# A change to a kernel

A Trainium2 kernel in Tile for eight cores. Each change is traced through the code before it is run; then its result is given, and at the end why.

## The inputs

From the reference program:

~~~python
D_MODEL = 1024
BATCH = 1
SEQ = 256
DEPTH = 1
CHUNK = 64
Q_BLOCK = 128
RWKV_WIDTH = D_MODEL // 2
RWKV_HEAD = 64
RWKV_HEADS = RWKV_WIDTH // RWKV_HEAD
DECAY_LORA = 64
AAA_LORA = 64
GATE_LORA = 128
DIFF_WIDTH = D_MODEL - RWKV_WIDTH
DIFF_HEAD = 64
DIFF_HEADS = DIFF_WIDTH // (2 * DIFF_HEAD)
MEM_LEN = 256
XATTN_HEADS = 4
XATTN_HEAD = D_MODEL // XATTN_HEADS
N_EXPERTS = 32
TOP_K = 4
D_FF = D_MODEL
SWIGLU_LIMIT = 7.0
SWIGLU_ALPHA = 1.702
MOE_BLOCK = 256
NORM_EPS = 1e-5
GN_EPS = 64e-5
RWKV_COL_SIZES = (RWKV_WIDTH, RWKV_WIDTH, RWKV_WIDTH, DECAY_LORA, AAA_LORA, GATE_LORA)
SHIFT_COLS = sum(RWKV_COL_SIZES)
IN_COLS = SHIFT_COLS + 3 * DIFF_WIDTH
kernel_name = "hybrid_rwkv7_diffattn_moe_block"
~~~

The reference program's inputs, by name, type and shape, before any split over the cores:

~~~text
x: bfloat16 [1, 256, 1024]
mem: bfloat16 [1, 256, 1024]
norm1_g: bfloat16 [1, 1024]
w_in: bfloat16 [1, 1024, 3328]
mu_shift: bfloat16 [1, 1792]
w0: bfloat16 [1, 512]
w2: bfloat16 [1, 64, 512]
a0: bfloat16 [1, 512]
a2: bfloat16 [1, 64, 512]
g2: bfloat16 [1, 128, 512]
k_k: bfloat16 [1, 512]
k_a: bfloat16 [1, 512]
r_k: bfloat16 [1, 8, 64]
lnx_g: bfloat16 [1, 512]
lnx_b: bfloat16 [1, 512]
lam_q1: bfloat16 [1, 64]
lam_k1: bfloat16 [1, 64]
lam_q2: bfloat16 [1, 64]
lam_k2: bfloat16 [1, 64]
subln_g: bfloat16 [1, 128]
w_out: bfloat16 [1, 1024, 1024]
norm2_g: bfloat16 [1, 1024]
mem_norm_g: bfloat16 [1, 1024]
wq_x: bfloat16 [1, 1024, 1024]
wkv_x: bfloat16 [1, 1024, 2048]
wo_x: bfloat16 [1, 1024, 1024]
norm3_g: bfloat16 [1, 1024]
router_w: bfloat16 [1, 1024, 32]
router_b: bfloat16 [1, 32]
moe_w1: bfloat16 [1, 32, 1024, 2048]
moe_b1: bfloat16 [1, 32, 2048]
moe_w2: bfloat16 [1, 32, 1024, 1024]
moe_b2: bfloat16 [1, 32, 1024]
final_g: bfloat16 [1024]
~~~

## The kernel

This version passes the check below. Parts that the changes do not touch are left out, as marked.

~~~python
import math
import ml_dtypes
import numpy as np
import concourse.bass as bass
from concourse import mybir
F32 = mybir.dt.float32
BF = mybir.dt.bfloat16
F16 = mybir.dt.float16
FR = mybir.dt.float32r
ACT = mybir.ActivationFunctionType
ALU = mybir.AluOpType
AX = mybir.AxisListType
G8 = [list(range(8))]
C3 = ("core_a", "core_b", "hbm")
KAP = math.exp(-0.5)
CAP = 64
def input_shard_spec():
    return {
        "w2": (None, None, C3),
        "a2": (None, None, C3),
        "g2": (None, None, C3),
        "w0": (None, C3),
# ... lines 23 to 34 left out
def const_table():
    cols, off = [], {}
    def add(name, a):
        a = np.asarray(a, np.float32)
        full = np.zeros((128, a.shape[1]), np.float32)
        full[: a.shape[0]] = a
        off[name] = (sum(c.shape[1] for c in cols), a.shape[1])
        cols.append(full)
    i = np.arange(128)
    r, c = i[:, None], i[None, :]
    same = lambda n: (r // n) == (c // n)
# ... lines 46 to 71 left out
    add("iota", np.tile(np.where(np.arange(64) < CAP, np.arange(64) + 1, -1000)[None, :], (128, 1)))
# ... lines 73 to 78 left out
def kernel(tc, ins, outs):
    nc = tc.nc
    out = outs[0]
    V, S, P, T = nc.vector, nc.scalar, nc.gpsimd, nc.tensor
# ... lines 83 to 90 left out
    idram = nc.inline_tensor(np.concatenate([eye, dup], 1).astype(np.float16), name="itab")
    nsp = coff["split"]
    with (
        tc.tile_pool(name="keep", bufs=1) as kp,
        tc.tile_pool(name="w", bufs=4) as wp,
        tc.tile_pool(name="psA", bufs=5, space=bass.MemoryType.PSUM) as psA,
        tc.tile_pool(name="psB", bufs=3, space=bass.MemoryType.PSUM) as psB,
    ):
        def pa(shape=(128, 512), dt=F32, name="pa"):
            return psA.tile(list(shape), dt, name=name, tag="pa")
        def pb(shape=(128, 512), dt=F32, name="pb"):
            return psB.tile(list(shape), dt, name=name, tag="pb")
        kp0 = kp
        cstB = kp.tile([128, ctab.shape[1] - nsp], BF, name="cstB")
        def C(name, p0=0, p1=128):
            o, w = coff[name]
            return cstA[p0:p1, o : o + w] if o < nsp else cstB[p0:p1, o - nsp : o - nsp + w]
        pool_p1 = tc.tile_pool(name="p1", bufs=1)
        p1 = pool_p1.__enter__()
        cstA = p1.tile([128, nsp], BF, name="cstA")
        lda, ldp = nc.scalar.dma_start, nc.gpsimd.dma_start
        chain = []
        def gate(d, src):
            tc.add_manual_dep(
                d.ins, src.ins.name,
                mybir.DependencyInfo(mybir.DependencyClass.Sync, mybir.DependencyReason.DATA), reason="issue order",
            )
        def ld(depth=4, /, **kw):
            d = nc.sync.dma_start(**kw)
            if len(chain) >= depth:
                gate(d, chain[-depth])
            chain.append(d)
            return d
        lds = nc.sync.dma_start
        onef = kp.tile([128, 128], F32, name="onef")
        V.memset(onef[:], 1.0)
        warm = kp.tile([1, 1], F32, name="warm")
        V.memset(warm[:], 0.0)
        S.activation(warm[:], warm[:], ACT.Exp)
        xt = kp.tile([128, 2, 1024], BF, name="xt")
        x = ins["x"]
        itab = kp.tile([128, 256], F16, name="itab_s")
        i16 = itab[:, 0:128]
        g1b = p1.tile([128, 1024], BF, name="g1b", tag="gain")
# ... lines 135 to 139 left out
        wA = p1.tile([128, 8, 832], BF, name="wA")
        pid2 = pid_sp // 2
        def ldw(dst, n, src, depth=4):
            ld(depth, out=wA[:, :, dst : dst + n], in_=win[:, :, bass.ds(src, n)])
# ... lines 144 to 148 left out
        lora = p1.tile([128, 2, 64], BF, name="lora")
        colb = kp.tile([128, 12], BF, name="colb")
        colc = kp.tile([128, 2], BF, name="colc")
# ... lines 152 to 169 left out
        g2w = p1.tile([128, 64], BF, name="g2w")
        ldp(out=colc[:, 0:1], in_=col(mu[1664:1792]))
        ldp(out=g2w[:], in_=ins["g2"][0])
        lamt = p1.tile([128, 4, 64], BF, name="lamt")
# ... lines 174 to 177 left out
        pool_pm = tc.tile_pool(name="pm", bufs=1, side="right")
        pm = pool_pm.__enter__()
        memt = pm.tile([128, 2, 1024], BF, name="memt")
        ld(out=memt[:], in_=ins["mem"][0].rearrange("(b p) f -> p b f", p=128))
        gmb = pm.tile([128, 1024], BF, name="gmb")
        ld(out=gmb[:], in_=ins["mem_norm_g"][0:1, :].partition_broadcast(128)[:, 0, :])
        wkv = ins["wkv_x"][0].rearrange("(k p) f -> p k f", p=128)
        wk = pm.tile([128, 8, 256], BF, name="wk")
        wv = pm.tile([128, 8, 256], BF, name="wv")
        ld(out=wk[:], in_=wkv[:, :, bass.ds(pid2 * 256, 256)])
        ld(out=wv[:], in_=wkv[:, :, bass.ds(pid2 * 256 + 1024, 256)])
        wout = p1.tile([128, 1024], BF, name="wout")
        ld(out=wout[0:64, :], in_=ins["w_out"][0, bass.ds(pid_sp * 64, 64), :])
        ld(out=wout[64:128, :], in_=ins["w_out"][0, bass.ds(pid_sp * 64 + 512, 64), :])
        wo = pm.tile([128, 2, 512], BF, name="wo")
        ld(out=wo[:], in_=ins["wo_x"][0].rearrange("(k p) f -> p k f", p=128))
        wq = kp.tile([128, 8, 256], BF, name="wq")
        ld(out=wq[:], in_=ins["wq_x"][0].rearrange("(k p) f -> p k f", p=128))
        g4 = pm.tile([4, 3, 256], BF, name="g4")
        for i, v in enumerate([ins["norm2_g"][0], ins["norm3_g"][0], ins["final_g"][:]]):
            lds(out=g4[:, i, :], in_=v.rearrange("(j f) -> j f", j=4))
        rw = kp.tile([128, 8, 32], BF, name="rw")
        lds(out=rw[:], in_=ins["router_w"][0].rearrange("(k p) f -> p k f", p=128))
        rbb = kp.tile([128, 32], BF, name="rbb")
        lds(out=rbb[:], in_=ins["router_b"][0:1, :].partition_broadcast(128)[:, 0, :])
        b1t = kp.tile([4, 2048], BF, name="b1t")
        lds(out=b1t[:], in_=ins["moe_b1"][0])
        b2t = kp.tile([32, 1024], BF, name="b2t")
# ... lines 206 to 208 left out
        def unit_tile(pool, key, tag):
            e, kind = key
            wunits[key] = pool.tile([128, 8, 1024], BF, name=f"wu{e}{kind}", tag=tag)
        def load_pieces(key, qs):
            e, kind = key
            t = wunits[key]
            src = {"g": w1d[e, :, 0:1024], "l": w1d[e, :, 1024:2048], "w": w2d[e]}[kind]
            src = src.rearrange("(k p) f -> p k f", p=128)
            for q in qs:
                if kind == "w":
                    ks, cs = slice(2 * (q % 4), 2 * (q % 4) + 2), slice(512 * (q // 4), 512 * (q // 4) + 512)
                else:
                    ks, cs = slice(q, q + 1), slice(0, 1024)
                ld(4, out=t[:, ks, cs], in_=src[:, ks, cs])
        def load_unit(pool, key, tag):
            unit_tile(pool, key, tag)
            load_pieces(key, range(8))
# ... lines 226 to 232 left out
        def rsqrt(out, xin, n, eps=None, floor=None):
            rsn[0] += 1
            nm = f"rq{rsn[0]}"
            ta = kp.tile([128, n], F32, name=nm + "a")
            tb = kp.tile([128, n], F32, name=nm + "b")
            tp = kp.tile([128, n], F32, name=nm + "p")
            tx = kp.tile([128, n], F32, name=nm + "x")
# ... lines 240 to 258 left out
        def bc3(ap, n):
            return ap.rearrange("p (o f) -> p o f", o=1).to_broadcast([128, n, 128])
        def stats_T(src, gain, dst, off, nm, mul, p1, after=None):
            ss = p1.tile([128, 2], F32, name=nm + "ss")
            rs = p1.tile([128, 2], F32, name=nm + "rs")
            dg = p1.tile([128, 2, 128], F32, name=nm + "dg", tag="dg")
            xgs = []
            for b in range(2):
                xg = p1.tile([128, 1024], F16, name=nm + f"xg{b}", tag=f"xg{b}")
                mul.tensor_tensor(xg[:], src[:, b, :], gain[:], op=ALU.mult)
                xgs.append(xg)
            for b in range(2):
                xg = xgs[b]
                sq = p1.tile([128, 1024], BF, name=nm + "sq", tag="nsq")
# ... lines 273 to 285 left out
            def bcast():
                ps = pb((128, 256), name=nm + "rb")
                T.matmul(ps[:], lhsT=onef[:], rhs=dg[:].rearrange("p a t -> p (a t)"), start=True, stop=True)
                return ps
            return rs, bcast
        xT1 = p1.tile([128, 8, 257], F16, name="xT1")
        V.memset(xT1[:, :, 0:1], 0.0)
        xrs, xrb = stats_T(xt, g1b, xT1, 1, "x", V, p1)
        def proj2m(c0s, name):
            ps = pa((128, len(c0s), 129), name=name)
            for i, c0 in enumerate(c0s):
                for k in range(8):
                    for h in range(2):
                        T.matmul(
                            ps[64 * h : 64 * h + 64, i, :], lhsT=wA[:, k, c0 : c0 + 64],
                            rhs=xT1[:, k, 128 * h : 128 * h + 129],
                            start=(k == 0), stop=(k == 7), tile_position=(0, 64 * h), skip_group_check=True,
                        )
            return ps
        def proj2e(ps, name):
            n = ps.shape[1]
            t = p1.tile([128, n, 129], F32, name=name + "t")
            V.tensor_tensor(
                t[:], ps[:], rsH[:].rearrange("p (o f) -> p o f", o=1).to_broadcast([128, n, 129]), op=ALU.mult
            )
            return t
        def shift(t, i, m, name):
            a = p1.tile([128, 128], F32, name=name + "a", tag="sha", bufs=2)
            o = p1.tile([128, 128], F16, name=name)
            S.activation(a[:], t[:, i, 1:129], ACT.Copy, scale=omu[:, m : m + 1])
            V.scalar_tensor_tensor(o[:], t[:, i, 0:128], cf[:, m : m + 1], a[:], op0=ALU.mult, op1=ALU.add)
            return o
# ... lines 318 to 325 left out
        rsF = p1.tile([128, 257], F32, name="rsF")
        V.memset(rsF[:, 0:1], 0.0)
        rsH = p1.tile([128, 129], F32, name="rsH")
# ... lines 329 to 331 left out
        cf = kp.tile([128, 12], F32, name="cf")
        V.tensor_copy(cf[:], pdup[:])
        omu = kp.tile([128, 5], F32, name="omu")
        V.tensor_scalar(omu[:], cf[:, 0:5], -1.0, 1.0, op0=ALU.mult, op1=ALU.add)
        half = kp.tile([128, 2], F32, name="half")
        V.tensor_scalar(half[:], cf[:, 5:7], 0.5, None, op0=ALU.mult)
        omka = kp.tile([128, 1], F32, name="omka")
        V.tensor_scalar(omka[:], cf[:, 8:9], -1.0, 1.0, op0=ALU.mult, op1=ALU.add)
        blk = kp.tile([128, 2], FR, name="blk")
# ... lines 341 to 343 left out
        sqk = p1.tile([128, 128], FR, name="sqk")
# ... lines 345 to 348 left out
        thw = p1.tile([128, 128], F16, name="thw")
# ... lines 350 to 360 left out
        inv = p1.tile([128, 2], F32, name="inv")
        rsqrt(inv[:], pss[:], 2, floor=1e-24)
        dgk = p1.tile([128, 2, 128], F32, name="dgk", tag="dg")
# ... lines 364 to 374 left out
        sg = p1.tile([128, 2, 128], F32, name="sg")
# ... lines 376 to 379 left out
        sc = p1.tile([128, 2, 128], F32, name="sc")
        V.tensor_tensor_scan(sc[:, 0, :], C("reset"), sig, 0.0, op0=ALU.mult, op1=ALU.add)
        V.tensor_tensor(sc[:, 1, :], sc[:, 0, :], sig, op=ALU.subtract)
        ep = p1.tile([128, 2, 128], F32, name="ep")
        en = p1.tile([128, 128], F32, name="en")
        S.activation(en[:], sc[:, 0, :], ACT.Exp, scale=KAP)
        S.activation(ep[:], sc[:], ACT.Exp, scale=-KAP)
        k2 = p1.tile([128, 128], F32, name="k2")
        V.tensor_scalar(k2[:], a_, cf[:, 8:9], omka[:], op0=ALU.mult, op1=ALU.add)
        V.tensor_tensor(k2[:], k2[:], k_[:], op=ALU.mult)
        KR = p1.tile([128, 2, 128], FR, name="KR")
        Kh = p1.tile([128, 128], FR, name="Kh")
        V.tensor_tensor(Kh[:], k2[:], en[:], op=ALU.mult)
        V.tensor_tensor(KR[:, 1, :], r_[:], ep[:, 0, :], op=ALU.mult)
        kap = p1.tile([128, 128], F32, name="kap")
        V.scalar_tensor_tensor(kap[:], k_[:], cf[:, 7:8], pinv[:], op0=ALU.mult, op1=ALU.mult)
        V.tensor_tensor(KR[:, 0, :], kap[:], ep[:, 1, :], op=ALU.mult)
        bb = p1.tile([128, 128], F32, name="bb")
        V.tensor_tensor(bb[:], kap[:], a_, op=ALU.mult)
        Bh = p1.tile([128, 128], FR, name="Bh")
        V.tensor_tensor(Bh[:], bb[:], en[:], op=ALU.mult)
        F4 = p1.tile([128, 3, 128], F16, name="F4")
# ... lines 402 to 406 left out
        gm = p1.tile([128, 2, 4, 128], F16, name="gm")
        N_ = p1.tile([128, 2, 2, 128], F16, name="N1", tag="NN", bufs=2)
        B1 = p1.tile([128, 2, 128], F16, name="B1")
        B2 = p1.tile([128, 2, 128], F16, name="B2")
# ... lines 411 to 426 left out
        Tc = p1.tile([128, 2, 2, 128], F16, name="T1", tag="TT", bufs=2)
        fl3 = lambda t: t[:].rearrange("p a b t -> p (a b) t")
        V.tensor_tensor(fl3(Tc), fl3(N_), bc3(i16, 4), op=ALU.add)
# ... lines 430 to 442 left out
        tk = p1.tile([128, 4, 2, 64], F16, name="tk")
        S.copy(tk[:].rearrange("p q j t -> p q (j t)"), ptk[:])
        tz = p1.tile([128, 2, 2, 64], F16, name="tz")
# ... lines 446 to 448 left out
        RH = p1.tile([128, 2, 2, 64], F16, name="RH")
# ... lines 450 to 454 left out
        def l2(t, a):
            return t[:, a].rearrange("p b t -> p (b t)")
        for lev in range(3):
# ... lines 458 to 462 left out
            Nn = p1.tile([128, 2, 2, 128], F16, name=f"N{2 << lev}", tag="NN", bufs=2)
            V.tensor_copy(Nn[:, 0], pu[:])
            S.copy(Nn[:, 1], pl[:])
            N_ = Nn
# ... lines 467 to 472 left out
            Tn = p1.tile([128, 2, 2, 128], F16, name=f"T{2 << lev}", tag="TT", bufs=2)
# ... lines 474 to 476 left out
        for lev, Bm in enumerate((B1, B2)):
# ... lines 478 to 480 left out
            Pm = p1.tile([128, 2, 128], F16, name=f"Pm{lev}")
            V.tensor_scalar(Pm[:, 0, :], pp[:, 0, :], -1.0, None, op0=ALU.mult)
            S.activation(Pm[:, 1, :], pp[:, 1, :], ACT.Copy, scale=-1.0)
            Tn = p1.tile([128, 2, 2, 128], F16, name=f"Tm{lev}", tag="TT", bufs=2)
# ... lines 485 to 501 left out
        nWG = p1.tile([128, 2, 2, 64], F16, name="nWG")
# ... lines 503 to 509 left out
        CT = {}
# ... lines 511 to 517 left out
        ctt = p1.tile([128, 64], F16, name="ctt")
        H = [None] * 4
        for c in range(3):
# ... lines 521 to 540 left out
            Hn = p1.tile([128, 64], F16, name=f"H{c + 1}")
            V.tensor_copy(Hn[o, :], ph[o, :])
            H[c + 1] = Hn[o, :]
        QT = p1.tile([128, 128], F16, name="QT")
        V.tensor_tensor(QT[:], pq[:], KR[:, 1, :], op=ALU.add)
        rkb = p1.tile([128, 128], FR, name="rkb")
# ... lines 547 to 549 left out
        bon = p1.tile([128, 2], F32, name="bon")
        V.tensor_copy(bon[:], pbon[:])
        bvt = p1.tile([128, 2, 64], F16, name="bvt")
# ... lines 553 to 559 left out
        qz = p1.tile([128, 2, 256], F16, name="qz")
        V.memset(qz[0:64, 1, :], 0.0)
        V.memset(qz[64:128, 0, :], 0.0)
        kd = p1.tile([128, 256], F16, name="kd")
        def proj(c0, m, name):
            ps = pb((128, 256), name=name)
            for k in range(8):
                T.matmul(ps[0:m, :], lhsT=wA[:, k, c0 : c0 + m], rhs=xT1[:, k, 1:257], start=(k == 0), stop=(k == 7))
            return ps
# ... lines 569 to 573 left out
        gdt = p1.tile([128, 257], F32, name="gdt")
        V.tensor_tensor(gdt[:], pgd[:], rsF[:], op=ALU.mult)
        gdm = kp.tile([128, 2], F32, name="gdm")
        gate(V.tensor_copy(gdm[:, 0:1], colc[:, 0:1]), plw_i)
        gate(V.tensor_scalar(gdm[:, 1:2], colc[:, 0:1], -1.0, 1.0, op0=ALU.mult, op1=ALU.add), plw_i)
        sln = kp.tile([128, 1], F32, name="sln")
        gate(V.tensor_scalar(sln[64:128, :], colc[64:128, 1:2], 0.8, None, op0=ALU.mult), gram_inst)
        gda = p1.tile([128, 256], F32, name="gda")
        P.tensor_scalar(gda[:], gdt[:, 1:257], gdm[:, 1:2], None, op0=ALU.mult)
        V.scalar_tensor_tensor(gda[:], gdt[:, 0:256], gdm[:, 0:1], gda[:], op0=ALU.mult, op1=ALU.add)
        sgd = p1.tile([128, 256], F16, name="sgd")
# ... lines 585 to 588 left out
        gg = p1.tile([64, 256], F32, name="gg")
        S.copy(gg[:], pgg[0:64, :])
        yT = p1.tile([128, 256], F16, name="yT")
        mv = p1.tile([128, 2, 2], F32, name="mv")
        pys = []
        for j in range(2):
# ... lines 595 to 606 left out
            st = p1.tile([128, 6], F32, name=f"st{j}")
            V.bn_stats(st[:], py[:])
            V.bn_aggr(mv[:, j, :], st[:])
        rsy = p1.tile([128, 2], F32, name="rsy")
        rsqrt(rsy[:], mv[:, :, 1], 2, eps=64e-5)
        pyT = pa((64, 2, 256), F16, name="pyT")
        for j in range(2):
            yn = p1.tile([128, 64], F16, name=f"yn{j}")
# ... lines 615 to 617 left out
        o1 = p1.tile([64, 256], F32, name="o1")
# ... lines 619 to 621 left out
        vd = p1.tile([128, 2, 128], F16, name="vd")
# ... lines 623 to 631 left out
        lp = p1.tile([128, 2, 64], F32, name="lp")
        lv = lamt[:].rearrange("p (a b) f -> p a b f", b=2)
        gate(V.tensor_tensor(lp[:], lv[:, :, 0, :], lv[:, :, 1, :], op=ALU.mult), gram_inst)
        ls = p1.tile([128, 2], F32, name="ls")
        V.tensor_reduce(ls[:], lp[:], axis=AX.X, op=ALU.add)
        S.activation(ls[:], ls[:], ACT.Exp)
        nlam = p1.tile([128, 1], F32, name="nlam")
# ... lines 639 to 641 left out
        dsc = p1.tile([128, 2, 2], F32, name="dsc")
        V.tensor_scalar(dsc[:, 0, :], xrs[:], 0.125, None, op0=ALU.mult)
        V.tensor_scalar(dsc[:, 1, :], xrs[:], -0.125, None, op0=ALU.mult)
        oss = p1.tile([128, 2], F32, name="oss")
        ors = p1.tile([128, 2], F32, name="ors")
        ods, pscs = [], []
        pidh_v = pid_v % 2
        for i in range(2):
            nk = 128 * (i + 1)
            psc = pb((128, 2, 256), name="psc")
            for c in range(2):
                if i == 1:
                    T.matmul(
                        psc[:, c, 0:128], lhsT=qz[:, c, 128:256], rhs=kd[:, 0:128],
                        start=True, stop=True, skip_group_check=True,
                    )
                T.matmul(
                    psc[:, c, nk - 128 : nk], lhsT=qz[:, c, 128 * i : 128 * i + 128], rhs=kd[:, nk - 128 : nk],
                    start=True, stop=False, skip_group_check=True,
                )
                T.matmul(
                    psc[:, c, nk - 128 : nk], lhsT=um[0:1, 0:128], rhs=um[0:1, 128:256],
                    start=False, stop=True, skip_group_check=True,
                )
            pscs.append(psc)
        for i in range(2):
            nk = 128 * (i + 1)
            psc = pscs[i]
            mx = p1.tile([128, 2], F32, name=f"mx{i}")
            V.tensor_reduce(mx[:], psc[:, :, 0:nk], axis=AX.X, op=ALU.max)
            V.tensor_scalar(mx[:], mx[:], dsc[:, 1, i : i + 1], None, op0=ALU.mult)
            pe = p1.tile([128, 2, 256], F16, name=f"pe{i}")
            sm = p1.tile([128, 2], F32, name=f"sm{i}")
            for c in range(2):
                S.activation(
                    pe[:, c, 0:nk], psc[:, c, 0:nk], ACT.Exp, bias=mx[:, c : c + 1], scale=dsc[:, 0, i : i + 1],
                    accum_out=sm[:, c : c + 1],
                )
            V.reciprocal(sm[:], sm[:])
            V.tensor_tensor(sm[:, 1:2], sm[:, 1:2], nlam[:], op=ALU.mult)
            at = p1.tile([128, 256], F16, name=f"at{i}")
# ... lines 683 to 685 left out
            )
            pat = pb((128, 256), F16, name="pat")
            for kt in range(i + 1):
                T.transpose(pat[:, 128 * kt : 128 * kt + 128], at[:, 128 * kt : 128 * kt + 128], i16)
            aT = p1.tile([128, 256], F16, name=f"aT{i}")
            S.copy(aT[:, 0:nk], pat[:, 0:nk])
            po = pb((128, 128), name="po")
            for kt in range(i + 1):
                T.matmul(
                    po[:], lhsT=aT[:, 128 * kt : 128 * kt + 128], rhs=vd[:, kt, :], start=(kt == 0), stop=(kt == i)
                )
            od = p1.tile([128, 128], F32, name=f"od{i}")
            V.tensor_copy(od[:], po[:])
            osq = p1.tile([128, 128], F16, name=f"osq{i}")
            S.activation(osq[:], po[:], ACT.Square, scale=128.0**-0.5, accum_out=oss[:, i : i + 1])
            ods.append(od)
        rsqrt(ors[:], oss[:], 2, eps=1e-5)
        pot = pb((128, 256), F16, name="pot")
        for i in range(2):
            on = p1.tile([128, 64], F16, name=f"on{i}")
            V.tensor_scalar(on[:], ods[i][:, bass.ds(pidh_v * 64, 64)], ors[:, i : i + 1], None, op0=ALU.mult)
            T.transpose(pot[64:128, 128 * i : 128 * i + 128], on[:], i16)
        V.tensor_scalar(yT[64:128, :], pot[64:128, :], sln[64:128, :], None, op0=ALU.mult)
        own = kp.tile([128, 1], F32, name="own")
        oo = coff["own"][0]
        gate(V.tensor_copy(own[:], cstB[:, bass.ds(pid_v + oo - nsp, 1)]), kd_inst)
        sx = kp.tile([128, 2, 32], BF, name="sx")
        for b in range(2):
            V.tensor_scalar(sx[:, b, :], C(f"sum{b}"), own[:], None, op0=ALU.mult)
        s1 = kp.tile([128, 2, 1024], F16, name="s1")
        for b in range(2):
            for hf in range(2):
# ... lines 718 to 721 left out
                )
                (S.copy if hf else V.tensor_copy)(s1[:, b, 512 * hf : 512 * hf + 512], ps[:])
                out_i = oi
        gj = kp0.tile([128, 3, 256], BF, name="gj")
        for i in range(3):
            ps = pb((128, 256), name="pgj")
            gate(T.matmul(ps[:], lhsT=C("jrep", 0, 4), rhs=g4[:, i, :], start=True, stop=True), out_i)
            S.copy(gj[:, i, :], ps[:])
        memT = pm.tile([128, 8, 256], F16, name="memT")
        mrs, mrb = stats_T(memt, gmb, memT, 0, "m", P, pm, out_i)
        rsM = pm.tile([128, 256], F32, name="rsM")
        S.copy(rsM[:], mrb()[:])
        pool_p1.__exit__(None, None, None)
        h2 = kp.tile([128, 256], F32, name="h2")
        r3 = kp.tile([128, 8, 256], F16, name="r3")
        lg = kp.tile([128, 33], F32, name="lg")
        P.memset(lg[:], 0.0)
        lgr = kp.tile([128, 8, 33], F32, name="lgr")
        pool_w2 = tc.tile_pool(name="w2p", bufs=3, reuse_waits="tile")
        wp2 = pool_w2.__enter__()
        pool_p2 = tc.tile_pool(name="p2", bufs=1, reuse_waits="tile")
        kp = pool_p2.__enter__()
        r1 = kp.tile([128, 2, 1024], F16, name="r1")
        def alltoall(dst, src):
            fl = lambda t: (t if isinstance(t, bass.AP) else t[:]).rearrange("p b f -> p (b f)")
            with tc.collective(replica_groups=G8, shared_outs=[fl(dst)], sems=1) as cc:
                (recv,) = cc.sems
                inc = cc.remote_dma_broadcast_einops(
                    fl(dst), fl(src), remote_sem=recv, rearrange="R (S p) f -> S (R p) f"
                )
                cc.wait_inc(recv, inc, acquire=[fl(dst)])
                return cc.last_trigger
# ... lines 754 to 756 left out
        def row_rs(hsrc, nm):
            sq = p2.tile([128, 256], BF, name=nm + "sq")
            ssf = p2.tile([128, 1], F32, name=nm + "ss")
            S.activation(sq[:], hsrc[:], ACT.Square, accum_out=ssf[:])
            return rs_from(ssf, nm)
        def rs_from(ssf, nm):
            rs = p2.tile([128, 1], F32, name=nm + "rs")
            ps = pa((128, 1), name=nm + "ps")
            T.matmul(ps[:], lhsT=bjf[:], rhs=ssf[:], start=True, stop=True)
            rsqrt(rs[:], ps[:], 1, eps=1e-5)
            return rs
        bjf = kp0.tile([128, 128], F32, name="bjf")
        P.tensor_copy(bjf[:], C("bj"))
        def warm_pe(n, after, w=512):
            pw_ = pb((128, 512), name="pwarm")
            for i in range(n):
                m = T.matmul(pw_[:, 0:w], lhsT=i16, rhs=wunits[(0, "g")][:, 0, 0:w], start=True, stop=True)
                if i == 0:
                    gate(m, after)
        ph1_i = [None]
        def sum4(recv, pieces, extra=()):
            ps = pa((128, 256), name="psum4")
            for n, rh in enumerate(extra):
                T.matmul(ps[:], lhsT=i16, rhs=rh, start=(n == 0), stop=False, skip_group_check=True)
            for j in range(4):
                o = ps[32 * j : 32 * j + 32, :]
                mm = [(lh, rh) for lh, rh in pieces(j)]
                for n, (lh, rh) in enumerate(mm):
                    ph1_i[0] = T.matmul(o, lhsT=lh, rhs=rh, start=(n == 0 and not extra), stop=(n == len(mm) - 1), tile_position=(0, 32 * j), skip_group_check=True)
            return ps
        ph1 = sum4(
            r1,
            lambda j: [(sx[:, b, :], xt[:, b, 256 * j : 256 * j + 256]) for b in range(2)]
            + [(C(f"sum{b}"), r1[:, b, 256 * j : 256 * j + 256]) for b in range(2)],
        )
        h1n = kp.tile([128, 256], F16, name="h1n")
        V.tensor_tensor(h1n[:], ph1[:], gj[:, 0, :], op=ALU.mult)
        h1 = kp.tile([128, 256], F32, name="h1")
        S.copy(h1[:], ph1[:])
        def rowT(src, nm):
            ps = pa((128, 2, 128), F16, name=nm + "p")
            for k in range(2):
                T.transpose(ps[:, k, :], src[:, 128 * k : 128 * k + 128], i16)
            t = kp.tile([128, 2, 128], F16, name=nm)
            V.tensor_copy(t[:], ps[:])
            return t
        hT = rowT(h1n, "hT")
        HT = kp.tile([128, 8, 2, 4, 32], F16, name="HT")
        htf = HT[:].rearrange("p r k j t -> p r (k j t)")
        rs2 = row_rs(h1, "n2")
        rsx = kp.tile([128, 8, 1], F32, name="rsx")
# ... lines 808 to 818 left out
        kmT = kp0.tile([128, 2, 256], F16, name="kmT")
        vmT = pm.tile([128, 2, 256], F16, name="vmT")
        def mem_kv():
            for wt, dst in ((wk, kmT), (wv, vmT)):
                for d in range(2):
                    ps = pb((128, 256), name="pkv")
                    for k in range(8):
                        ki = T.matmul(
                            ps[:], lhsT=wt[:, k, 128 * d : 128 * d + 128], rhs=memT[:, k, :], start=(k == 0), stop=(k == 7)
                        )
                        if k == 0:
                            gate(ki, ph1_i[0])
                    if dst is kmT:
                        V.tensor_tensor(dst[:, d, :], ps[:], rsM[:], op=ALU.mult)
                    else:
                        S.copy(dst[:, d, :], ps[:])
        mem_kv()
        vp = kp0.tile([128, 2, 512], F16, name="vp")
        for kt in range(2):
            ps = pb((128, 512), name="pvp")
            for d in range(2):
                T.matmul(
# ... lines 841 to 844 left out
        pool_w3 = tc.tile_pool(name="w3", bufs=2, side="right", reuse_waits="tile")
        wp3 = pool_w3.__enter__()
        rsq_ = kp.tile([128, 2, 2], F32, name="rsq_")
        V.tensor_scalar(rsq_[:, 0, :], rsx[:, 0:2, 0], 0.0625, None, op0=ALU.mult)
        V.tensor_scalar(rsq_[:, 1, :], rsx[:, 0:2, 0], -0.0625, None, op0=ALU.mult)
        qT = kp.tile([128, 2, 256], F16, name="qT")
        for d in range(2):
            ps = pa((128, 256), name="pqx")
            for k in range(8):
# ... lines 854 to 858 left out
                )
            (S.copy if d else V.tensor_copy)(qT[:, d, :], ps[:])
        xm = kp.tile([128, 2], F32, name="xm")
        xe = kp.tile([128, 2, 256], F16, name="xe")
        xsum = kp.tile([128, 2], F32, name="xsum")
        xT = kp.tile([128, 2, 2, 128], F16, name="xT")
        s2 = kp.tile([128, 2, 512], F16, name="s2")
        r2 = kp.tile([128, 2, 512], F16, name="r2")
        pxss = []
        for b in range(2):
            pxs = pa((128, 256), name=f"pxs{b}")
            for d in range(2):
                px_i = T.matmul(
                    pxs[:], lhsT=qT[:, d, 128 * b : 128 * b + 128], rhs=kmT[:, d, :], start=(d == 0), stop=(d == 1)
                )
            pxss.append(pxs)
        warm_pe(10, px_i, 128)
        for b in range(2):
            bs = slice(b, b + 1)
            V.tensor_reduce(xm[:, bs], pxss[b][:], axis=AX.X, op=ALU.max)
            V.tensor_tensor(xm[:, bs], xm[:, bs], rsq_[:, 1, bs], op=ALU.mult)
            S.activation(
                xe[:, b, :], pxss[b][:], ACT.Exp, bias=xm[:, bs], scale=rsq_[:, 0, bs], accum_out=xsum[:, bs]
            )
            pxt = pb((128, 2, 128), F16, name="pxt")
            for kt in range(2):
                T.transpose(pxt[:, kt, :], xe[:, b, 128 * kt : 128 * kt + 128], i16)
            V.tensor_copy(xT[:, b], pxt[:])
            V.reciprocal(xsum[:, bs], xsum[:, bs])
# ... lines 888 to 897 left out
        h1h = kp.tile([128, 256], F16, name="h1h")
        P.tensor_copy(h1h[:], h1[:])
        h1l = kp.tile([128, 256], F16, name="h1l")
# ... lines 901 to 906 left out
        h2g = kp.tile([128, 256], F16, name="h2g")
        V.tensor_tensor(h2g[:], ph2[:], gj[:, 1, :], op=ALU.mult)
        rs3 = row_rs(ph2, "n3")
        xT3 = rowT(h2g, "xT3")
        S.copy(h2[:], ph2[:])
        rows = "R (i p) f -> S (R p) i f"
        plg = pb((128, 32), name="plg")
        R = slice(0, 32)
        for k in range(8):
# ... lines 916 to 925 left out
        mo = kp.tile([32, 8], F32, name="mo")
        V.max(mo[:], lg[R, 0:32])
        nmo = kp.tile([32, 1], F32, name="nmo")
        V.tensor_scalar(nmo[:], mo[:, 0:1], -1.0, None, op0=ALU.mult)
        ego = kp.tile([32, 32], F32, name="ego")
        S.activation(ego[:], lg[R, 0:32], ACT.Exp, bias=nmo[:])
        gso = kp.tile([32, 1], F32, name="gso")
        V.scalar_tensor_tensor(
            ego[:], lg[R, 0:32], mo[:, 3:4], ego[:], op0=ALU.is_ge, op1=ALU.mult, accum_out=gso[:]
        )
        V.reciprocal(gso[:], gso[:])
        g16 = kp.tile([32, 32], F16, name="g16")
        V.tensor_scalar(g16[:], ego[:], gso[:], None, op0=ALU.mult)
        pgo = pb((32, 32), F16, name="pgo")
        T.transpose(pgo[:], g16[:], itab[0:32, 0:32])
        gT = kp0.tile([32, 32], F16, name="gT")
        V.tensor_copy(gT[:], pgo[:])
        pool_p2.__exit__(None, None, None)
        kp = kp0
        with tc.tile_pool(name="m", bufs=1, reuse_waits="tile") as mp:
            p2 = kp = mp
# ... lines 947 to 954 left out
            def bias(es, kind):
                co = 0 if kind == "g" else 1024
                tl = [pa((128, 512), name="phh") for _ in range(2)]
                for hf in range(2):
                    for ei, e in enumerate(es):
                        T.matmul(
                            tl[hf][64 * ei : 64 * ei + 64, :], lhsT=e4[:, e, :],
                            rhs=b1t[:, co + 512 * hf : co + 512 * hf + 512],
                            start=True, stop=False, skip_group_check=True, tile_position=(0, 64 * ei),
                        )
                return tl
            tl0 = [bias((0, 1), kind) for kind in ("g", "l")]
            m8 = mp.tile([128, 2, 8], F32, name="m8")
# ... lines 968 to 970 left out
            mk = mp.tile([128, 2, 4], BF, name="mk")
            V.tensor_tensor(mk[:], lo, m8[:, :, 3:4].to_broadcast([128, 2, 4]), op=ALU.is_ge)
            ppos = pb((128, 2, 4), name="ppos")
            T.matmul(ppos[:, 0, :], lhsT=C("triu"), rhs=mk[:, 0, :], start=True, stop=True, skip_group_check=True)
            T.matmul(ppos[:, 1, :], lhsT=C("triu"), rhs=mk[:, 1, :], start=True, stop=False, skip_group_check=True)
            T.matmul(ppos[:, 1, :], lhsT=C("ones"), rhs=mk[:, 0, :], start=False, stop=True, skip_group_check=True)
            cnt = mp.tile([128, 1], mybir.dt.int32, name="cnt")
            posm = mp.tile([128, 8], F32, name="posm")
# ... lines 979 to 984 left out
            sel01 = mp.tile([128, 8, 64], BF, name="sel01")
            sel = mp.tile([128, 8, 64], F16, name="sel")
            def make_sel(pos):
                V.tensor_tensor(
                    sel01[:],
                    iota.rearrange("p (o f) -> p o f", o=1).to_broadcast([128, 8, 64]),
                    pos[:].rearrange("p (e o) -> p e o", o=1).to_broadcast([128, 8, 64]),
                    op=ALU.is_equal,
                )
                for b in range(2):
                    V.tensor_scalar(
                        sel[:, 4 * b : 4 * b + 4, :], sel01[:, 4 * b : 4 * b + 4, :], lgr[:, b, 32:33], None, op0=ALU.mult
                    )
            make_sel(posm)
            xg = mp.tile([128, 8, 256], F16, name="xg")
            sel2 = sel[:].rearrange("p (b e) f -> p b (e f)", b=2)
            def gather():
                for q in range(4):
                    ps = pb((128, 2, 256), name="pxg")
                    for bk in range(2):
                        for b in range(2):
                            T.matmul(
                                ps[:, bk, :], lhsT=r3[:, 2 * q + b, 128 * bk : 128 * bk + 128], rhs=sel2[:, b, :],
                                start=(b == 0), stop=(b == 1),
                            )
                    (S.copy if q % 2 else V.tensor_copy)(xg[:, 2 * q : 2 * q + 2, :], ps[:])
            gather()
            eo = mp.tile([128, 2, 8], F32, name="eo")
            nm8 = mp.tile([128, 2], F32, name="nm8")
            V.tensor_scalar(nm8[:], m8[:, :, 0], -1.0, None, op0=ALU.mult)
            gs = mp.tile([128, 2], F32, name="gs")
            lof = mp.tile([128, 2, 4], F32, name="lof")
            V.tensor_copy(lof[:], lo)
            for b in range(2):
                S.activation(eo[:, b, 0:4], lof[:, b, :], ACT.Exp, bias=nm8[:, b : b + 1])
                S.activation(eo[:, b, 4:8], m8[:, b, 0:4], ACT.Exp, bias=nm8[:, b : b + 1], accum_out=gs[:, b : b + 1])
            V.reciprocal(gs[:], gs[:])
            gl = mp.tile([128, 2, 4], F32, name="gl")
# ... lines 1023 to 1026 left out
            gsel = mp.tile([128, 8, 64], F16, name="gsel")
            h2h = kmT[:, 0, :]
            glh = mp.tile([128, 2, 4], F32, name="glh")
            V.tensor_scalar(glh[:], gl[:], 0.5, None, op0=ALU.mult)
            def make_gsel():
                P.tensor_tensor(
                    gsel[:], sel01[:],
                    glh[:].rearrange("p b (e o) -> p (b e) o", o=1).to_broadcast([128, 8, 64]), op=ALU.mult,
                )
            make_gsel()
            gate(P.tensor_copy(h2h, h2[:]), cnt_i)
            gsT = mp.tile([128, 2, 2, 128], F16, name="gsT")
            def slots_T(dst):
                pgs = pb((128, 2, 2, 128), F16, name="pgs")
                gsf = gsel[:].rearrange("p (b r e) f -> p b r (e f)", b=2, r=2)
                for pr in range(2):
                    for b in range(2):
                        T.transpose(pgs[:, pr, b, :], gsf[:, b, pr, :], i16)
                S.copy(dst, pgs[:])
            h16 = lambda ap: ap.bitcast(F16).rearrange("p (b f) -> p b f", b=2)
            sA = [h16(xt[:, hf, :]) for hf in range(2)]
            rA = [h16(wq[:, 4 * hf : 4 * hf + 4, :].rearrange("p a f -> p (a f)")) for hf in range(2)]
            sq4 = onef[:].bitcast(BF)
            ss4 = mp.tile([128, 1], F32, name="ss4")
            ph3 = psB.tile([128, 256], F32, name="ph3", tag="pb")
            def up(es, kind, wt, load=None, tl=None):
                if load is not None:
                    load(kind)
                tl = bias(es, kind) if tl is None else tl
                for k in range(8):
                    for hf in range(2):
                        for ei, e in enumerate(es):
                            T.matmul(
                                tl[hf][64 * ei : 64 * ei + 64, :], lhsT=xg[:, k, 64 * e : 64 * e + 64],
                                rhs=wt(e, kind)[:, k, 512 * hf : 512 * hf + 512],
                                start=False, stop=(k == 7), skip_group_check=True, tile_position=(0, 64 * ei),
                            )
                return tl
            def swish(tl, ths=None):
                r = []
                for hf in range(2):
                    gmn = mp.tile([128, 512], F32, name="gmn", tag="gmn", bufs=2)
                    V.tensor_scalar(gmn[:], tl[hf][:], 7.0, None, op0=ALU.min)
                    th = mp.tile([128, 512], F32, name="th", tag="th", bufs=2)[:] if ths is None else ths[hf]
                    S.activation(th, gmn[:], ACT.Tanh, scale=0.851)
                    V.scalar_tensor_tensor(th, th, 1.0, gmn[:], op0=ALU.add, op1=ALU.mult)
                    r.append(th)
                return r
            def gated(th, tl, acs=None):
                r = []
                for hf in range(2):
                    ln = mp.tile([128, 512], F32, name="ln", tag="ln", bufs=1)
                    V.tensor_scalar(ln[:], tl[hf][:], 7.0, -7.0, op0=ALU.min, op1=ALU.max)
                    ac = mp.tile([128, 512], F16, name="ac", tag="ac", bufs=2)[:] if acs is None else acs[hf]
                    V.scalar_tensor_tensor(ac, ln[:], 1.0, th[hf], op0=ALU.add, op1=ALU.mult)
                    r.append(ac)
                return r
            def act_T(acs, aT):
                for hf in range(2):
                    pt = pb((128, 4, 128), F16, name="pact")
                    for k in range(4):
                        T.transpose(pt[:, k, :], acs[hf][:, 128 * k : 128 * k + 128], i16)
                    S.copy(aT[:, 4 * hf : 4 * hf + 4, :], pt[:])
            aTs = [mp.tile([128, 8, 128], F16, name=f"aT_{i}") for i in range(2)]
            wu = lambda e, kind: wunits[(e, kind)]
            act_T(gated(swish(up((0, 1), "g", wu, tl=tl0[0])), up((0, 1), "l", wu, tl=tl0[1])), aTs[0])
            slots_T(gsT[:])
            th1 = swish(up((2, 3), "g", wu))
            ac1 = gated(th1, up((2, 3), "l", wu))
            def layer2(es, aT, y, hf, wt):
                cs = slice(512 * hf, 512 * hf + 512)
                ps = pa((128, 512), name="pyy")
                for k in range(8):
                    for ei, e in enumerate(es):
                        T.matmul(
                            ps[64 * ei : 64 * ei + 64, :], lhsT=aT[:, k, 64 * ei : 64 * ei + 64],
                            rhs=wt(e)[:, k, cs],
                            start=(k == 0), stop=(k == 7), skip_group_check=True, tile_position=(0, 64 * ei),
                        )
                S.copy(y[:, 512 * hf : 512 * hf + 256], ps[:, 0:256])
                V.tensor_copy(y[:, 512 * hf + 256 : 512 * hf + 512], ps[:, 256:512])
            ys = [vp[:].rearrange("p a f -> p (a f)"), mp.tile([128, 1024], F16, name="y1")[:]]
            for pr in range(2):
                es = (2 * pr, 2 * pr + 1)
                aT = aTs[pr]
                y = ys[pr]
                if pr == 1:
                    act_T(ac1, aTs[1])
                for hf in range(2):
                    cs = slice(512 * hf, 512 * hf + 512)
                    layer2(es, aT, y, hf, lambda e: wunits[(e, "w")])
                    if pr == 0:
                        continue
                    for b in range(2):
                        ps = pa((128, 512), name="pcb")
                        for q in range(2):
                            T.matmul(ps[:], lhsT=gsT[:, q, b, :], rhs=ys[q][:, cs], start=(q == 0), stop=(q == 1))
                        (S.copy if b else V.tensor_copy)(sA[hf][:, b, :], ps[:])
            with tc.If(big > CAP):
                wbuf = [wp2.tile([128, 8, 1024], BF, name=f"wx{i}", tag="wu2") for i in range(2)]
                def wx(e, kind):
                    src = {"g": w1d[e, :, 0:1024], "l": w1d[e, :, 1024:2048], "w": w2d[e]}[kind]
                    nc.sync.dma_start(out=wbuf[e % 2][:], in_=src.rearrange("(k p) f -> p k f", p=128))
                scr = wp2.tile([128, 8, 1024], BF, name="wx2", tag="wu2")
# ... lines 1131 to 1158 left out
            flat = lambda t: t.rearrange("p b f -> p (b f)")
            with tc.collective(replica_groups=G8, shared_outs=[flat(t) for t in rA], sems=2) as cc:
                incs = [
                    cc.remote_dma_broadcast_einops(
                        flat(rA[hf]), flat(sA[hf]), remote_sem=cc.sems[hf], rearrange="R (S p) f -> S (R p) f"
                    )
                    for hf in range(2)
                ]
                for hf in range(2):
                    cc.wait_inc(cc.sems[hf], incs[hf], acquire=[flat(rA[hf])])
            for hf in range(2):
                js = slice(64 * hf, 64 * hf + 64)
                for j in (2 * hf, 2 * hf + 1):
                    o = ph3[32 * j : 32 * j + 32, :]
                    kw = dict(tile_position=(0, 32 * j), skip_group_check=True)
                    T.matmul(o, lhsT=itab[:, 32 * j : 32 * j + 32], rhs=h2h, start=True, stop=False, **kw)
                    T.matmul(o, lhsT=gT[:], rhs=b2t[:, 256 * j : 256 * j + 256], start=False, stop=False, **kw)
                    for b in range(2):
                        T.matmul(
                            o, lhsT=C(f"sum{b}"), rhs=rA[hf][:, b, 256 * (j % 2) : 256 * (j % 2) + 256],
                            start=False, stop=(b == 1), **kw,
                        )
                S.activation(sq4[js, :], ph3[js, :], ACT.Square, accum_out=ss4[js, :])
            rs4 = rs_from(ss4, "n4")
            fin = mp.tile([128, 256], BF, name="fin")
            V.scalar_tensor_tensor(fin[:], ph3[:], rs4[:], gj[:, 2, :], op0=ALU.mult, op1=ALU.mult)
            r4 = s1[:].rearrange("p b (c f) -> p (b c) f", c=4).bitcast(BF)
            with tc.collective(replica_groups=G8, shared_outs=[r4], sems=1) as cc:
                (recv,) = cc.sems
                inc = cc.remote_dma_broadcast_einops(
                    r4, fin[:], remote_sem=recv, repeat="R (i p) f -> S (R p) i f", sizes={"p": 16}
                )
                cc.wait_inc(recv, inc, acquire=[r4])
# ... lines 1192 to 1200 left out
~~~

## The check

Each version is built for the chip and then run in the instruction-level simulator with its race detector on. The run must end, and the outputs must be finite and agree with the reference within bounds. A version can fail by a data race, a semaphore race, a deadlock, NaN or inf, wrong values, a read of memory that it has not written, or a refusal by the build. The simulator fills memory that was never written with NaN and refuses most reads of bytes that still belong to an earlier tile. Tile gives a tile its slot at its first write; tiles of one tag take their slots in the order in which the code first writes them, while other ready work may be reordered; a deadlock over slots is found when the kernel is built. The race detector takes semaphore waits and drains, with what follows from them, as order. Queue order serves between TensorE's matmuls and transposes, except in the row-tile case below; on another engine it does not order a compute instruction's write after an earlier compute instruction's read, whatever the distance. It also counts as data races, when nothing orders them, two engines on one PSUM bank and 32-partition quadrant, reads included; two matmuls from different row tiles of one tiling mode into one bank and quadrant; and two Pool instructions in which different Q7 cores both read or both write the same 16 partitions, the cores being counted from each operand's start partition. A wait on an engine's compute instruction covers its earlier compute instructions. Most reads of SBUF or PSUM bytes last written under another tensor's name are refused, padding included.

## Change 1, to the kernel above

~~~diff
--- before.py
+++ after.py
@@ -934,12 +934,8 @@
             ego[:], lg[R, 0:32], mo[:, 3:4], ego[:], op0=ALU.is_ge, op1=ALU.mult, accum_out=gso[:]
         )
         V.reciprocal(gso[:], gso[:])
-        g16 = kp.tile([32, 32], F16, name="g16")
+        g16 = kp0.tile([32, 32], F16, name="g16")
         V.tensor_scalar(g16[:], ego[:], gso[:], None, op0=ALU.mult)
-        pgo = pb((32, 32), F16, name="pgo")
-        T.transpose(pgo[:], g16[:], itab[0:32, 0:32])
-        gT = kp0.tile([32, 32], F16, name="gT")
-        V.tensor_copy(gT[:], pgo[:])
         pool_p2.__exit__(None, None, None)
         kp = kp0
         with tc.tile_pool(name="m", bufs=1, reuse_waits="tile") as mp:
@@ -1091,6 +1087,10 @@
             wu = lambda e, kind: wunits[(e, kind)]
             act_T(gated(swish(up((0, 1), "g", wu, tl=tl0[0])), up((0, 1), "l", wu, tl=tl0[1])), aTs[0])
             slots_T(gsT[:])
+            pgo = pb((32, 32), F16, name="pgo")
+            T.transpose(pgo[:], g16[:], itab[0:32, 0:32])
+            gT = kp0.tile([32, 32], F16, name="gT")
+            V.tensor_copy(gT[:], pgo[:])
             th1 = swish(up((2, 3), "g", wu))
             ac1 = gated(th1, up((2, 3), "l", wu))
             def layer2(es, aT, y, hf, wt):
@@ -1112,6 +1112,12 @@
                 y = ys[pr]
                 if pr == 1:
                     act_T(ac1, aTs[1])
+                    T.matmul(ph3[:], lhsT=i16, rhs=h2h, start=True, stop=False, skip_group_check=True)
+                    for j in range(4):
+                        T.matmul(
+                            ph3[32 * j : 32 * j + 32, :], lhsT=gT[:], rhs=b2t[:, 256 * j : 256 * j + 256],
+                            start=False, stop=False, tile_position=(0, 32 * j), skip_group_check=True,
+                        )
                 for hf in range(2):
                     cs = slice(512 * hf, 512 * hf + 512)
                     layer2(es, aT, y, hf, lambda e: wunits[(e, "w")])
@@ -1171,8 +1177,6 @@
                 for j in (2 * hf, 2 * hf + 1):
                     o = ph3[32 * j : 32 * j + 32, :]
                     kw = dict(tile_position=(0, 32 * j), skip_group_check=True)
-                    T.matmul(o, lhsT=itab[:, 32 * j : 32 * j + 32], rhs=h2h, start=True, stop=False, **kw)
-                    T.matmul(o, lhsT=gT[:], rhs=b2t[:, 256 * j : 256 * j + 256], start=False, stop=False, **kw)
                     for b in range(2):
                         T.matmul(
                             o, lhsT=C(f"sum{b}"), rhs=rA[hf][:, b, 256 * (j % 2) : 256 * (j % 2) + 256],
~~~

### Trace

**Step 1. The hunks.**
- Hunk 1: `g16` moves from pool `p2` to `kp0` ("keep", bufs=1). Removed: the `pb` tile `pgo`, its PE transpose, `kp0` tile `gT`, and the Vector copy.
- Hunk 2: `pgo`, the transpose, `gT` and the copy return after `slots_T(gsT[:])`, before `up((2, 3), "g", wu)`.
- Hunk 3: in `pr == 1`, after `act_T(ac1, aTs[1])`, one full matmul of `h2h` into `ph3[:]` with `start=True`, then four bias matmuls into 32-partition slices. `ph3` has tag `pb`, psB, 3 slots.
- Hunk 4: the old `h2h` and bias matmuls in the last `hf`/`j` loop go; only the `rA` matmuls remain, with `start=False`.

**Step 2. Does `g16` survive until its later read?** It is written by `V.tensor_scalar(g16[:], ego[:], gso[:], ...)` while p2 is open. `pool_p2.__exit__` then frees p2, and mp reuses that space. In p2 the late transpose would have read a tile of a closed pool. The new line is `g16 = kp0.tile([32, 32], F16, name="g16")`, and `kp0` stays open to the end. Its inputs `ego` and `gso` are p2 tiles, but their reader is still traced before the exit. All 32×32 elements are written, and the transpose reads exactly these.

**Step 3. Space.** `g16` has 32 fp16 per partition, 64 bytes, plus padding. It joins keep for good; `gT` was there already. The totals cannot be formed from the printed lines, and growth is tiny. `gT` is now requested while pool "m" is open. Earlier keep tiles (`kmT`, `vp`, the old `gT`) were requested while p2 was open, so late requests from this pool are a used form; a small risk stays over how full the memory is at that point.

**Step 4. Is the moved transpose legal, and does a slot exist?** The input is fp16 on partitions 0–31, the identity `itab[0:32, 0:32]`, the output `pb((32, 32), F16)`. Each row has 32 elements: even and aligned, so the pair-wise transpose write described in the Trainium skill's PSUM page puts each element at its own address. The Vector copy reads PSUM and writes SBUF.

Tag `pb` in write order from here: `pact` hf0, `pact` hf1, `pgs`, `pgo`. The fourth takes the slot of `pact` hf0, released by `S.copy(aT[:, 4 * hf : ...], pt[:])`. That copy needs only PE transposes already issued. Next come `pact` hf0 and hf1 of `ac1`, in the slots of `pact` hf1 and `pgs`, both released by Scalar copies. Then `ph3` takes the slot of `pgo`, released by `V.tensor_copy(gT[:], pgo[:])`. That copy depends on the transpose, which depends on `g16`. No cycle.

**Step 5. Does holding `ph3` longer starve psB?** From `pr == 1` to the end, `ph3` keeps one of three banks. The printed requests after it are `layer2` → `pa`, `pcb` → `pa`, `rs_from` → `pa`. None is `pb`. Inside `tc.If(big > CAP)` lines 1131–1158 are left out; they may use the printed helpers `gather`, `slots_T` and `act_T`. Each such helper evacuates its tile without needing a later `pb` tile:
- gather: q=0 slot x, q=1 slot y, q=2 waits for the Vector copy of q=0, q=3 waits for the Scalar copy of q=1.
- act_T: two tiles, one copy each.

Two slots suffice for these. Whether the unseen lines hold three at once cannot be judged.

**Step 6. Does the one full matmul equal the four it replaces?** Before: `lhsT=itab[:, 32j:32j+32]`, output rows 32j..32j+31, giving `h2h` rows 32j onward. Now `lhsT=i16` is `itab[:, 0:128]`, [128,128], with rhs [128,256] and output [128,256]. Row m of the output is `h2h[m,:]` for all 128 rows. For j=0, 1 and 3 the rows 0–31, 32–63 and 96–127 agree. The free size 256 fp32 is 1 KiB, inside one bank.

Bias: j=0 takes `b2t[:, 0:256]`, j=3 `b2t[:, 768:1024]`, as in the removed line. K=32 on partitions 0–31 for both operands, M=32, row position 0, column 32j. The shapes match.

**Step 7. The accumulation bits.** The `start=True` matmul clears the bank on all four quadrants, then sets columns 0–255 in each. The bias matmuls add. The `rA` matmuls add: per j, b=0 with stop False, b=1 with stop True. Could another `start=True` clear these bits in between? `layer2`, `pcb` and any If tiles use other live PSUM tiles, and two live tiles never share a bank. No `start=True` remains on `ph3` after the first one, so the second `hf` trip does not erase anything. The sum is complete: `h2h`, bias, two `sum` terms.

**Step 8. Row tiles and PE order.** The full matmul uses all rows, the bias ones row tile 0 of the 32-row mode, the `rA` ones K=128 at (0, 32j). Do two different row tiles of one mode meet in one quadrant? The four bias matmuls all have row position 0 and each has its own quadrant. PE matmuls start and finish in program order by the Trainium skill's TensorE page, so queue order serves between these writes.

**Step 9. Who writes `h2h` before the earlier read?** `gate(P.tensor_copy(h2h, h2[:]), cnt_i)` is traced before `gsT` exists, so the new matmul is a tracked read after write, Pool → PE. `h2h` is `kmT[:, 0, :]`, the same tensor name as the bytes. The copy waits on `cnt_i` and `h2`, neither dependent on `layer2`. The removed matmul read `h2h` after the If, and the new one reads it before; any later writer would be ordered behind this reader. `b2t` is declared in keep, with its load in the left-out lines 206–208, traced earlier. `gT` is written by Vector in Hunk 2, before `pr == 1`.

**Step 10. Engines on the `ph3` bank.** The first non-PE access is `S.activation(sq4[js, :], ph3[js, :], ACT.Square, ...)`. For hf=0 it reads quadrants 0–1, then PE adds into quadrants 2–3 for hf=1; Tile serializes same-bank pairs, and the quadrants differ anyway. The `fin` read on Vector comes after `rs4`, which needs `ss4` from both Scalar reads. The new writes precede all of these as tracked writes. No remote or semaphore line changes: `cc.wait_inc(..., acquire=[flat(rA[hf])])` still precedes the `rA` reads.

**Step 11. Weighing.** No certain fault was met. Possible faults, by rank: unseen If lines needing a third `pb` slot (a deadlock at build), then space in keep. The riskiest new access is the late read of `g16`, closed by `g16 = kp0.tile(...)`; next is the early hold of `ph3`, closed by the printed later tiles all being `pa`. The version is forecast to pass.

Verdict before the run: it passes the check (chance of passing: 86 in 100).

### Result

The version deadlocked.

~~~text
concourse.bass_interp.DeadlockException: Deadlock detected!
Tile pxg_1726 (needed by I-1705, BassTileConditionalBlock from kernel.py::1131) is waiting for a slot of tag 'pb' of pool 'psB' (bufs=3); only 1 of that tag's slots is held (by ph3_1394), but this control-flow block can't start until as many are free as its body uses.
If the tiles on a line above must be live at the same time, raise bufs= for their tag or give some of them another tag.
Core 0, ins I-2070, InstRemoteDMABroadcastHostgenTriggerAnt from kernel.py::1168 deadlocked waiting for instruction I-2055, InstTensorTensor from kernel.py::1164 to complete in instruction I-2070
Core 0, ins I-2070, InstRemoteDMABroadcastHostgenTriggerAnt from kernel.py::1168 deadlocked waiting for instruction I-2059, InstTensorTensor from kernel.py::1164 to complete in instruction I-2070
Core 0, ins I-2071, InstRemoteDMABroadcastHostgenTriggerAnt from kernel.py::1168 deadlocked waiting for instruction I-2070, InstRemoteDMABroadcastHostgenTriggerAnt from kernel.py::1168 to start in instruction I-2071
Core 0, ins I-2072, InstRemoteWaitInc from kernel.py::1174 deadlocked waiting for instruction I-2070, InstRemoteDMABroadcastHostgenTriggerAnt from kernel.py::1168 to complete in instruction I-2072
Core 0, ins I-2072, InstRemoteWaitInc from kernel.py::1174 deadlocked waiting for instruction I-2071, InstRemoteDMABroadcastHostgenTriggerAnt from kernel.py::1168 to start in instruction I-2072
Core 0, ins I-2073, InstRemoteWaitInc from kernel.py::1174 dea
~~~

## Trying a fix

The message says that the block from line 1131, `with tc.If(big > CAP):`, cannot start because `ph3_1394` holds one of the three `pb` slots. This control-flow block needs as many `pb` slots free as its body uses. Its tile `pxg_1726` carries the name used in `gather`, whose loop requests four `pb` tiles, so the body needs all three slots. Reuse inside the body does not lower that number. Hunk 3's `T.matmul(ph3[:], ...)` gives `ph3` its slot before the If, and its last reader, `fin`, is traced after it: a cycle. The triggers and waits after the If are followers; the last line is cut. A repair must first write `ph3` after the If. Another tag or pool would need a ninth PSUM bank or a smaller existing tag.

~~~diff
--- before.py
+++ after.py
@@ -1113,10 +1113,4 @@
                 if pr == 1:
                     act_T(ac1, aTs[1])
-                    T.matmul(ph3[:], lhsT=i16, rhs=h2h, start=True, stop=False, skip_group_check=True)
-                    for j in range(4):
-                        T.matmul(
-                            ph3[32 * j : 32 * j + 32, :], lhsT=gT[:], rhs=b2t[:, 256 * j : 256 * j + 256],
-                            start=False, stop=False, tile_position=(0, 32 * j), skip_group_check=True,
-                        )
                 for hf in range(2):
                     cs = slice(512 * hf, 512 * hf + 512)
@@ -1164,4 +1158,10 @@
                             V.tensor_tensor(sA[hf][:, b, :], ps[:], sA[hf][:, b, :], op=ALU.add)
             flat = lambda t: t.rearrange("p b f -> p (b f)")
+            T.matmul(ph3[:], lhsT=i16, rhs=h2h, start=True, stop=False, skip_group_check=True)
+            for j in range(4):
+                T.matmul(
+                    ph3[32 * j : 32 * j + 32, :], lhsT=gT[:], rhs=b2t[:, 256 * j : 256 * j + 256],
+                    start=False, stop=False, tile_position=(0, 32 * j), skip_group_check=True,
+                )
             with tc.collective(replica_groups=G8, shared_outs=[flat(t) for t in rA], sems=2) as cc:
                 incs = [
~~~

With the five matmuls after the If, `ph3` is the next `pb` tile behind the body's tiles, as in the passing kernel, so all three slots can be free when the block starts. The matmuls stay ahead of the exchange and need none of its data. `h2h` and `b2t` were already read after the If, and `gT` lies in keep. The single `start=True` still precedes every add. What remains is a fault that the deadlock hid, such as in the late `gT`; that weighs little. Chance of passing: 91 in 100.

The patched version passed the check.

The run confirms that the slot cycle is gone and the moved matmuls give right values; the patched version was not run on a chip. The patch cures the fault. It gives up the early sum ahead of `layer2` and the If, and keeps the single full matmul. That the body calls `gather` was a guess at left-out lines. "Another tag or pool would need a ninth PSUM bank or a smaller existing tag" is not shown by the printed lines: `ph3` could request tag `pa`, which adds no bank. That is untested, and whether the body leaves one of the five `pa` slots free is not printed. "A repair must first write `ph3` after the If" is too strong: it is enough that `ph3` holds no slot that the block needs when it starts, and copying the early sum out of PSUM before the If would also free the slot.

## Why change 1 failed

The message itself gives the deciding rule: where the body uses no tile that already holds a slot of the tag, as here, a conditional block starts only when as many slots of that tag are free as its body uses. A tile held from before the block to a reader that depends on the block can never be released in time. Before the change the early `psB.tile(...)` request held nothing, because a slot is taken at the first write, and that write stood after the If.

On a chip. The build stops while the instructions are being ordered, so no program exists and nothing reaches a chip.

The trace in hindsight. Step 5 went wrong. It saw that `ph3` "keeps one of three banks" over the If and named `gather` as a possible tenant, then rotated its four tiles through two slots and concluded "Two slots suffice". This treats the body as ordinary code whose tiles may wait for each other, which was assumed without checking.

The printed code gave the warning, though not the body's exact demand: `bufs=3`, less one for `ph3`, against the four `pxg` tiles of `gather`, a function whose only printed call follows it at once and which was therefore likely defined for reuse. Step 11 ranked a slot deadlock first among the possible faults, but then closed the early hold "by the printed later tiles all being `pa`", which passes over the If that step 5 had discussed.

The slot rotation of step 4 and the bit account of step 7 recount correctly; neither looks at the block's start. The patched version keeps the matmuls that step 7 counted and only moves them behind the If.

To carry over. When a change leaves a tile's first write before a `tc.If` and its last read waiting for that block, subtract every such tile of the tag that the body itself does not use from `bufs` and compare the rest with the slots the body uses as a whole. That tiles inside the body could take turns in fewer slots does not show that the block can start with fewer: it may still count on every slot of the tag.
